# A change to a kernel

A Trainium2 kernel in raw Bass. Each change is traced through the code before it is run; then its result is given, and at the end why.

## The inputs

From the reference program:

~~~python
D_MODEL = 1024
BATCH = 1
SEQ = 256
DEPTH = 2
D_MIX = D_MODEL
HEAD_DIM = 64
A_HEADS = 6
A_DIM = A_HEADS * HEAD_DIM
IDX_HEADS = 4
IDX_DIM = 64
TOPK_MAX = 256
Q_BLOCK = 128
B_HEADS = 6
B_DK = 64
B_DV = 64
B_DIM = B_HEADS * B_DV
HGRN_CHUNK = 64
C_GROUPS = 4
C_DIM = D_MIX - A_DIM - B_DIM
C_GROUP_DIM = C_DIM // C_GROUPS
C_CHUNK = 128
ROPE_THETA = 10000.0
F_DENSE = 2816
N_EXPERTS = 8
TOP_K = 2
F_EXPERT = 3584
N_DENSE = (DEPTH + 1) // 2
N_MOE = DEPTH // 2
EPS = 1e-6
IN_WIDTHS = (A_DIM, HEAD_DIM, HEAD_DIM, IDX_HEADS * IDX_DIM, IDX_DIM, IDX_HEADS, B_HEADS * B_DK, B_HEADS * B_DK, B_HEADS * B_DV, B_HEADS * B_DV, 2 * C_DIM)
IN_DIM = sum(IN_WIDTHS)
N_HEADS = 16
HEAD_DIM_2 = D_MODEL // N_HEADS
HD = N_HEADS * HEAD_DIM_2
ROT_DIM = HEAD_DIM_2 // 4
ROPE_THETA_2 = 500000.0
N_KV_GROUPS = 2
HEADS_PER_GROUP = N_HEADS // N_KV_GROUPS
CMP_LEN = 32
CMP_STRIDE = 16
CMP_HIDDEN = 256
SLC_LEN = 64
SLC_TOPK = 16
WIN = 512
D_FF = 2816
CONV_W = 3
RMS_EPS = 1e-6
def setup_inputs(seed=0):
    out = dict(first_inputs(seed))
    for name, value in second_inputs(seed + 1).items():
        if name != "x":
            out[name + "_2"] = value
    return out
def setup_inputs(seed=0):
    import zlib
    import numpy as np
    out = dict(_drawn_inputs(seed))
    spreads = {}
    factors = {'hgrn_out_norm': 5.776,
     'gmlp_vnorm_g': 6.969,
     'gmlp_vnorm_b': 5.397,
     'gmlp_b_s': 8.0,
     'a_norm_2': 4.771,
     'a_b_f_2': 2.905,
     'a_q_gain_2': 8.0,
     'a_k_gain_2': 7.431,
     'kv_norm_2': 8.0,
     'kc_pe_2': 8.0,
     'vc_pe_2': 62.87,
     'kc_gain_2': 22.422,
     'ks_gain_2': 8.0,
     'kw_gain_2': 8.0,
     'b_norm_2': 8.0,
     'b_b_gate_2': 47.689,
     'b_q_gain_2': 8.0,
     'f_norm_2': 2.732,
     'f_conv_b_2': 5.722}
    for name, (base, spread) in spreads.items():
        noise = np.random.default_rng([zlib.crc32(name.encode()), seed]).standard_normal(out[name].shape)
        drawn = base * np.exp(spread * noise) if base else spread * noise
        out[name] = __import__('jax').numpy.asarray(drawn.astype(out[name].dtype))
    for name, factor in factors.items():
        out[name] = (out[name] * factor).astype(out[name].dtype)
    return out
~~~

## The kernel

This version passes the check below. Parts that the changes do not touch are left out, as marked.

~~~python
from contextlib import ExitStack, contextmanager
import numpy as np
import concourse.bass as bass
from concourse import mybir
F32 = mybir.dt.float32
F32R = mybir.dt.float32r
I32 = mybir.dt.int32
U32 = mybir.dt.uint32
ALU = mybir.AluOpType
ACT = mybir.ActivationFunctionType
AX = mybir.AxisListType
P = 128
D = 1024
KC = D // P
T = 256
TB = T // P
HD = 64
EPS = 1e-6
NEG = -1e30
GONE = -3e38
# ... lines 21 to 25 left out
IN_DIM = 2884
F_DENSE = 2816
N_EXPERTS, F_EXPERT = 8, 3584
HEADS2 = 16
FA_DIM = 3 * D + HEADS2
N_CMP = 15
KV_DIM = 768
NSA_DIM = D + 3 * HEADS2
MOE_SLOTS = 6 * N_EXPERTS * F_EXPERT // 512
FG = 512
NT = FG // P
# ... lines 37 to 42 left out
C_ID = 0
# ... lines 44 to 84 left out
        self.parts, self.nth, self.first, self.last, self._at = [], [], [], [], []
        n = 0
        for kind, nh, W, turn in parts:
# ... lines 88 to 112 left out
    def got(self, sem, k=1):
        self.waited[sem] = self.waited.get(sem, 0) + k
        return self._value(self.waited[sem], sem)
    def sent(self, sem, k=1):
        self.signalled[sem] = self.signalled.get(sem, 0) + k
        return self._value(self.signalled[sem], sem)
    @contextmanager
    def loop(self, n, rates):
        before = (dict(self.waited), dict(self.signalled))
# ... lines 122 to 130 left out
def build(nc, a, consts, out):
    with ExitStack() as ctx:
        def semaphore(name):
            return ctx.enter_context(nc.semaphore(name))
# ... lines 135 to 157 left out
        gain_free = semaphore("gain_free")
# ... lines 159 to 163 left out
        cmp_free = semaphore("cmp_free")
        w_used = semaphore("w_used")
# ... lines 166 to 171 left out
        x_ready = semaphore("x_ready")
# ... lines 173 to 177 left out
        heads_tr = semaphore("heads_tr")
# ... lines 179 to 207 left out
        conv_tr = semaphore("conv_tr")
        conv_sb = semaphore("conv_sb")
        raw_tr = semaphore("raw_tr")
# ... lines 211 to 217 stand in the diff
        bgate_added = semaphore("bgate_added")
        gates_sig = semaphore("gates_sig")
        lin_evac = semaphore("lin_evac")
        rows_ready = semaphore("rows_ready")
# ... lines 222 to 230 left out
        heads_ready = semaphore("heads_ready")
# ... lines 232 to 244 left out
        dup_ready = semaphore("dup_ready")
        blk_lo = semaphore("blk_lo")
        cmp_out = semaphore("cmp_out")
        kc_normed = semaphore("kc_normed")
        dve_step = semaphore("dve_step")
# ... lines 250 to 253 left out
        ld_cmp = semaphore("ld_cmp")
        ld_gain = semaphore("ld_gain")
# ... lines 256 to 260 left out
        def sb(name, shape, dt=F32):
# ... lines 262 to 266 left out
        xT_hi = sb("xT_hi", [P, KC, T], F32R)
        xT_lo = sb("xT_lo", [P, KC, T], F32R)
        aT_hi = sb("aT_hi", [P, NT, T], F32R)
        aT_lo = sb("aT_lo", [P, NT, T], F32R)
        X = sb("X", [P, TB, D])
        Zf = sb("Z", [P, TB * FA_DIM])
        mix = sb("mix", [P, TB, D])
        const = sb("const", [P, C_END])
        small = sb("small", [P, 624])
        lp = sb("lp", [P, 576])
        arena = sb("arena", [P, 11520])
        ps = ctx.enter_context(nc.psum_tensor("ps", [P, 8, 512], F32))
        ident = const[:, C_ID:C_ID + P]
        ones = const[:, C_M01 + P:C_M01 + 2 * P]
        def zrows(width):
            return Zf[:, 0:TB * width].rearrange("p (b n) -> p b n", b=TB)
        acc = Zf[:, 0:2048].rearrange("p (b n) -> p b n", b=TB)
        H = Zf[:, 2048:4096].rearrange("p (b n) -> p b n", b=TB)
# ... lines 285 to 298 left out
        rstd = sm(2)
        stat_a = sm(32)
        stat_b = sm(32)
        rowmax, negmax, rowsum, rinv = (sm(16, i=4) for _ in range(4))
        cos1, sin1 = sm(64, b=2), sm(64, b=2)
        cos2, sin2 = sm(16, b=2), sm(16, b=2)
        cosc, sinc = sm(8), sm(8)
# ... lines 306 to 327 left out
        ar = Cut(arena)
        mod = ar(3 * D, m=3)
        a1 = ar.at
        attP = ar(1024)
# ... lines 332 to 337 left out
        attP_b = ar(1024)
        idx_rel = ar(1024)
# ... lines 340 to 342 left out
        ar.at = a1
        h_QK = ar(1536)
        h_W = ar(1536, i=2)
        ar.at = a1 + 6144
# ... lines 347 to 357 left out
        ar.at = a1 + 3072
# ... lines 359 to 362 left out
        ar.at = 0
        kvT = ar(4 * T, n=4)
        kv_v = ar(512, b=2)
        kcT = ar(32, g=2)
        vcr = ar(128, rows=N_CMP, g=2)
        b2 = ar.at
        attP2 = ar(1024)
        attT2 = ar(1024)
        qa, ka = ar(TB * HEADS2 * 66, b=2), ar(TB * HEADS2 * 66, b=2)
        attP2b, attT2b = ar(1024), ar(1024)
# ... lines 373 to 380 stand in the diff
        convT = ar(44 * 4)
        conv_rows = ar(512, j=4)
# ... lines 383 to 408 stand in the diff
        both = [("heads", 4, 66, None)] * 2
        four = [("full", 4, (b + 1) * P, "only") for b in range(TB)]
        fa = Attention(both + both + four + both + four + both + four + four, count)
# ... lines 412 to 414 left out
        def twice(x, shape):
            return x.unsqueeze(2).to_broadcast(shape)
# ... lines 417 to 425 left out
        ar.at = a1
# ... lines 427 to 443 left out
        ksg, kwg, kcg = lp[:, 144:208], lp[:, 208:272], lp[:, 272:336]
        bgate = lp[:, 336:384]
        nqg = lp[:, 384:448]
        plan = []
        def rows(w, c0, nk, f0, nf):
# ... lines 449 to 457 left out
        def linears():
# ... lines 459 to 467 left out
            for n in "kv":
                w = a[f"{n}c_w1_2"]
                s[f"{n}c"] = [(8, 256, rows(w, 0, 8, 0, 256)), (8, 256, rows(w, 8, 8, 0, 256))]
            s["nsa_in"] = linear_slots(a["b_w_in_2"][0], NSA_DIM)
            s["nsa_out"] = linear_slots(a["b_w_out_2"][0], D)
            return s
# ... lines 474 to 480 stand in the diff
        def first_slot(i):
            return max(0, 6 * i - 2)
        def gate_slot(g):
            return max(0, 3 * g - 1)
        LEN, BASE = [], {}
# ... lines 486 to 495 left out
        def _(sp):
# ... lines 497 to 499 left out
            def load(src, nk, nf):
                nonlocal n
                r = n % RAW
                if n >= RAW:
                    sp.wait_ge(w_used, n - RAW + 1)
                dst = raw[:, r, 0:nk * nf].rearrange("p (k f) -> p k f", k=nk)
                sp.dma_start(dst, src).then_inc(raw_full[r], 16)
                n += 1
# ... lines 508 to 556 left out
        def _(pool):
            counts = Counts(pool)
            got, sent = counts.got, counts.sent
            def load(dst, src, sem, **how):
                pool.dma_start(dst, src, **how).then_inc(sem, 16)
# ... lines 562 to 567 left out
            def gain_row(src):
                pool.wait_ge(gain_free, got(gain_free))
                load(gain, src.partition_broadcast(P), ld_gain)
# ... lines 571 to 606 left out
            gain_row(a["a_norm_2"][0])
            def conv_params(l):
                pool.wait_ge(conv_free, got(conv_free))
                load(conv_rows[0:44, 0:3, :], a["f_conv_w_2"][l].rearrange("j (t p) -> t j p", p=P), ld_conv)
                load(conv_rows[0:44, 3, :], a["f_conv_b_2"][l].rearrange("(t p) -> t p", p=P), ld_conv)
# ... lines 612 to 623 stand in the diff
            counts = Counts(act)
            got, sent = counts.got, counts.sent
            n, stop = [0], [ROUTED]
            def split():
# ... lines 628 to 630 left out
                if k >= HI:
                    act.wait_ge(w_used, k - HI + 1)
                act.activation(w_hi[:, k % HI, 0:LEN[k]], raw[:, r, 0:LEN[k]], ACT.Copy).then_inc(w_hi_ready, 1)
                n[0] += 1
            def upto(k):
                while n[0] <= min(k, stop[0] - 1):
                    split()
            def linear(name):
                upto(BASE[name] + len(SL[name]) - 1 + HI - 1)
            def experts(to, base):
                def silu(i, k):
                    act.wait_ge(w_used, k + 1)
# ... lines 643 to 645 left out
                def act_high():
                    act.wait_ge(to.act_tr, got(to.act_tr))
                    act.activation(aT_hi[:, :, 0:P], ps[:, 2, :].rearrange("p (j t) -> p j t", j=NT),
                                   ACT.Copy).then_inc(to.act_hi, 1)
                def gathered_high(e):
                    x0 = e % 2 * P
                    act.wait_ge(to.gathered, got(to.gathered))
                    for k in range(2):
                        act.activation(xT_hi[:, 4 * k:4 * k + 4, x0:x0 + P],
                                       ps[:, 6 + k, :].rearrange("p (c t) -> p c t", c=4),
                                       ACT.Copy).then_inc(to.xg_hi_ready, 1)
                def back_columns():
                    act.wait_ge(to.back_tr, got(to.back_tr))
                    act.activation(backT, ps[:, 3, 0:T], ACT.Copy).then_inc(to.back_sb, 1)
                def expert_rows(k):
                    act.wait_ge(w_used, k + 1)
                    act.activation(e_out.rearrange("p (k n) -> p k n", k=2), ps[:, 4:6, :],
                                   ACT.Copy).then_inc(to.out_sb, 1)
# ... lines 664 to 679 left out
                upto(base + first_slot(len(GROUPS) - 1) + 5 + HI - 1)
                act_high()
# ... lines 682 to 693 stand in the diff
                    act.activation(H[:, b, :], src[:, b, :], ACT.Square, accum_out=sumsq[:, b:b + 1]).then_inc(sumsq_ready, 1)
            def root(x, times=1):
                for _ in range(times):
                    act.wait_ge(root_in, got(root_in))
                    act.activation(x, x, ACT.Sqrt).then_inc(root_out, 1)
            def norm():
                act.wait_ge(x_ready, got(x_ready))
                square_sums(X)
                root(rstd)
                to_columns()
            def attend(at, bufs, Ts, places_of, heads=()):
                heads = iter(heads)
                def exps(i):
                    _, nh, W = at.parts[i]
# ... lines 708 to 714 left out
                def copies(i):
                    kind, nh, W = at.parts[i]
# ... lines 717 to 730 left out
                def out_high(i):
                    act.wait_ge(att_out, at.scored(i))
                    o = at.outs(i) - 1
                    hi, _ = places_of(i)
# ... lines 735 to 744 left out
            def copy_heads(dst, banks, rows_):
                act.wait_ge(heads_tr, got(heads_tr))
                for k, (bank, w) in enumerate(banks):
                    act.activation(dst[0:rows_, 512 * k:512 * k + w], ps[0:rows_, bank, 0:w], ACT.Copy).then_inc(heads_sb, 1)
# ... lines 749 to 843 left out
            act.wait_ge(x_ready, got(x_ready))
# ... lines 845 to 849 left out
            for s in (sinc, cosc):
                act.activation(s[0:N_CMP, :], s[0:N_CMP, :], ACT.Sin).then_inc(sines, 1)
# ... lines 852 to 854 left out
            act.activation(stat_b, stat_b, ACT.Exp, scale=-1.0).then_inc(lf_exp, 1)
            act.wait_ge(lf_exp, sent(lf_exp))
            act.wait_ge(lf_one, got(lf_one))
            act.activation(stat_b, stat_b, ACT.Ln).then_inc(lf_ln, 1)
# ... lines 859 to 862 left out
            def conv_layer(name):
                act.wait_ge(conv_tr, got(conv_tr))
                act.activation(convT, ps[:, 7, 0:176], ACT.Copy).then_inc(conv_sb, 1)
                norm()
                dense(name, True)
# ... lines 868 to 899 stand in the diff
        @block.tensor
        def _(pe):
# ... lines 902 to 908 left out
                return [w[:, k % of, 0:LEN[k]].rearrange("p (k f) -> p k f", k=nk)
                        for w, of in ((w_hi, HI), (w_lo, RAW))]
            def three(out_, lh, ll, rh, rl, start, stop):
# ... lines 912 to 918 stand in the diff
                while i < len(slots):
                    nk, nf, _ = slots[i]
                    per = KC // nk
                    if gi >= 2:
                        pe.wait_ge(lin_evac, got(lin_evac))
                    for part in range(per):
                        hi, lo = slot(nk)
                        for k in range(nk):
                            c = part * nk + k
                            for b in range(blocks):
                                if cond:
                                    xh, xl = (x[:, c // 2, c % 2 * P:c % 2 * P + P] for x in (xT_hi, xT_lo))
                                else:
                                    xh, xl = (x[:, c, b * P:(b + 1) * P] for x in (xT_hi, xT_lo))
# ... lines 933 to 947 stand in the diff
            def attend(at, bufs, Ts, ops):
                def transposed(i):
                    kind, nh, W = at.parts[i]
# ... lines 951 to 970 left out
                def scores(i):
                    q, k, _, heads = ops[i]
                    _, nh, W = at.parts[i]
# ... lines 974 to 982 left out
                def sums(i):
                    v = ops[i][2]
                    _, nh, W = at.parts[i]
# ... lines 986 to 1012 left out
            def dense():
                def hidden(g, m):
                    hi, lo = slot(KC)
# ... lines 1016 to 1119 left out
            for l in range(2):
# ... lines 1121 to 1132 left out
                for b in range(TB):
                    W = (b + 1) * P
# ... lines 1135 to 1161 left out
                def products(level):
                    W = h_W[:, level % 2, :]
# ... lines 1164 to 1251 left out
            pe.wait_ge(heads_ready, got(heads_ready))
# ... lines 1253 to 1264 left out
            def conv_layer(l):
                pe.wait_ge(ld_conv, 32 * (l + 1))
                for j in range(4):
                    last = pe.transpose(ps[:, 7, j * 44:(j + 1) * 44], conv_rows[0:44, j, :], ident[0:44, 0:44])
                last.then_inc(conv_tr, 1)
                pe.wait_ge(conv_sb, got(conv_sb))
                to_columns(H)
                dense()
# ... lines 1273 to 1325 stand in the diff
            def nsa_blocks(hb, copied):
                g = hb // 2
                qT = nqT[hb % 2]
# ... lines 1329 to 1342 left out
        def _(dve):
# ... lines 1344 to 1347 left out
            def split():
                k = n[0]
                dve.wait_ge(w_hi_ready, got(w_hi_ready))
                dve.tensor_tensor(w_lo[:, k % RAW, 0:LEN[k]], raw[:, k % RAW, 0:LEN[k]],
                                  w_hi[:, k % HI, 0:LEN[k]].bitcast(F32), ALU.subtract).then_inc(w_lo_ready, 1)
                n[0] += 1
            def upto(k):
                while n[0] <= min(k, stop[0] - 1):
                    split()
            def step(ins):
                ins.then_inc(dve_step, 1)
                dve.wait_ge(dve_step, sent(dve_step))
            def tt(o, x, y, op):
                step(dve.tensor_tensor(o, x, y, op))
            def ts(o, x, s1, op0, s2=None, op1=None):
                if op1 is None:
                    step(dve.tensor_scalar(o, x, s1, None, op0))
                else:
# ... lines 1366 to 1372 stand in the diff
                    nk, nf, _ = slots[i]
                    per = KC // nk
# ... lines 1375 to 1394 stand in the diff
                dve.wait_ge(sumsq_ready, got(sumsq_ready, 2))
                gains[0] += 16
                dve.wait_ge(ld_gain, gains[0])
                inv_root(rstd, sumsq, D)
                scale = gain
                if adaptive:
                    stt(mod[:, 1, :], mod[:, 1, :], 1.0, gain, ALU.add, ALU.mult)
                    scale = mod[:, 1, :]
                for b in range(TB):
                    stt(H[:, b, :], X[:, b, :], rstd[:, b:b + 1], scale, ALU.mult, ALU.mult)
                    if adaptive:
                        tt(H[:, b, :], H[:, b, :], mod[:, 0, :], ALU.add)
# ... lines 1407 to 1414 stand in the diff
                    dve.wait_ge(lin_evac, sent(lin_evac))
                return evac
            def into_residual(gate):
                def evac(gi, bank, f, nf):
# ... lines 1419 to 1424 left out
                    beat().then_inc(lin_evac, 1)
                    dve.wait_ge(lin_evac, sent(lin_evac))
                return evac
            mods = [0]
            def ada(name):
# ... lines 1430 to 1432 left out
                cb = condT.unsqueeze(2).to_broadcast([P, KC, P])
                dve.tensor_tensor(xT_lo[:, 0:4, :].rearrange("p a (b m) -> p (a b) m", b=2), cb, xT_hi[:, 0:4, :].rearrange("p a (b m) -> p (a b) m", b=2).bitcast(F32), ALU.subtract).then_inc(cond_cols, 1)
# ... lines 1435 to 1438 left out
                def evac(gi, bank, f, nf):
                    dve.tensor_tensor(flat[:, f:f + nf], flat[:, f:f + nf], ps[:, bank, 0:nf], ALU.add).then_inc(lin_evac, 1)
                    dve.wait_ge(lin_evac, sent(lin_evac))
                linear(name, evac)
            def beat():
                return dve.tensor_copy(tick[:, 1:2], tick[:, 0:1])
# ... lines 1445 to 1457 left out
            def rope(x, nh, half, cos, sin, tmp, rows_=P):
                x1, x2 = x[:, :, 0:half], x[:, :, half:2 * half]
                cb = cos.unsqueeze(1).to_broadcast([rows_, nh, half])
                sb_ = sin.unsqueeze(1).to_broadcast([rows_, nh, half])
                t = [m[:, 0:nh * half].rearrange("p (h d) -> p h d", h=nh) for m in tmp]
                for o, x_, y in ((t[0], x1, cb), (t[1], x2, sb_), (t[2], x2, cb), (t[3], x1, sb_)):
                    dve.tensor_tensor(o, x_, y, ALU.mult).then_inc(dve_step, 1)
                dve.wait_ge(dve_step, sent(dve_step, 4))
                tt(x1, t[0], t[1], ALU.subtract)
                tt(x2, t[2], t[3], ALU.add)
            def attend(at, bufs, places_of, ops):
                def maxima(i):
                    _, nh, W = at.parts[i]
# ... lines 1471 to 1475 left out
                    for h in range(nh):
                        dve.tensor_tensor_reduce(
                            out=bufs[s % 3][:, h * 256:h * 256 + W],
                            in0=ps[:, 4 * (1 - s % 2) + h % 2, (h // 2) * 256:(h // 2) * 256 + W], in1=mask,
                            scale=HD ** -0.5, scalar=GONE, op0=ALU.add, op1=ALU.max,
# ... lines 1481 to 1625 left out
            def head_norm(dst, src, nh, g, rows_=P, sq=None):
                x = src
                t = sq[0:rows_, 0:nh * HD].rearrange("p (h d) -> p h d", h=nh)
                tt(t, x, x, ALU.mult)
                step(dve.tensor_reduce(stat_a[0:rows_, 0:nh], t, AX.X, ALU.add))
                inv_root(stat_a[0:rows_, 0:nh], stat_a[0:rows_, 0:nh], HD)
                tt(dst, x, stat_a[0:rows_, 0:nh].unsqueeze(2).to_broadcast([rows_, nh, HD]), ALU.mult)
                tt(dst, dst, g[0:rows_, :].unsqueeze(1).to_broadcast([rows_, nh, HD]), ALU.mult)
# ... lines 1634 to 1647 left out
            for l in range(2):
                ada(f"ada{l}0")
                beat().then_inc(x_ready, 1)
# ... lines 1651 to 1657 stand in the diff
                             cos1[:, b, :], sin1[:, b, :], rope_t)
                for i, col in enumerate((AK, IK)):
                    step(dve.tensor_copy(k_twice[:, i], twice(z[:, :, col:col + HD], [P, TB, 2, HD])))
                dve.tensor_scalar(iw_half, z[:, :, IW:IW + IDX_HEADS], IDX_HEADS ** -0.5, None, ALU.mult).then_inc(heads_ready, 1)
                dve.wait_ge(heads_ready, sent(heads_ready))
                for b in range(TB):
                    W = (b + 1) * P
# ... lines 1665 to 1854 left out
                beat().then_inc(gain_free, 1)
                dve.wait_ge(gain_free, sent(gain_free))
            beat().then_inc(x_ready, 1)
            dve.wait_ge(x_ready, sent(x_ready))
            dve.wait_ge(sumsq_ready, got(sumsq_ready, 2))
            gains[0] += 16
            dve.wait_ge(ld_gain, gains[0])
# ... lines 1862 to 1864 left out
            beat().then_inc(gain_free, 1)
            dve.wait_ge(gain_free, sent(gain_free))
# ... lines 1867 to 1871 left out
            for b in range(TB):
                angles(posf[:, b:b + 1], inv2, 8, sin2[:, b, :], cos2[:, b, :])
            angles(posf[0:N_CMP, 2:3], inv2[0:N_CMP, :], 8, sinc[0:N_CMP, :], cosc[0:N_CMP, :])
            beat().then_inc(angles_ready, 1)
            dve.wait_ge(angles_ready, sent(angles_ready))
            beat().then_inc(x_ready, 1)
# ... lines 1878 to 1884 stand in the diff
            log_sigmoid(fa_logf, fa_logf, lf_t)
            beat().then_inc(fa_logf_ready, 1)
            dve.wait_ge(fa_logf_ready, sent(fa_logf_ready))
            for src0, dst, g in ((0, qa, qg), (D, ka, kg)):
# ... lines 1889 to 1903 left out
            beat().then_inc(heads_ready, 1)
            dve.wait_ge(heads_ready, sent(heads_ready))
# ... lines 1906 to 1911 left out
            beat().then_inc(gain_free, 1)
            dve.wait_ge(gain_free, sent(gain_free))
            linear("fa_out", into_residual(False))
            def conv_layer(name):
                beat().then_inc(x_ready, 1)
                dve.wait_ge(x_ready, sent(x_ready))
# ... lines 1918 to 1922 left out
                beat().then_inc(gain_free, 1)
                dve.wait_ge(gain_free, sent(gain_free))
            conv_layer("conv0")
            beat().then_inc(cmp_free, 1)
# ... lines 1927 to 1996 stand in the diff
            def gates_of(b, hb, kind):
                return z[:, b, D + kind * HEADS2 + 4 * hb:D + kind * HEADS2 + 4 * hb + 4]
# ... lines 1999 to 2010 left out
            beat().then_inc(gain_free, 1)
            dve.wait_ge(gain_free, sent(gain_free))
# ... lines 2013 to 2037 left out
~~~

## The check

Each version is built for the chip and then run in the instruction-level simulator with its race detector on. The run must end, and the outputs must be finite and agree with the reference within bounds. A version can fail by a data race, a semaphore race, a deadlock, NaN or inf, wrong values, a read of memory that it has not written, or a refusal by the build. The simulator fills memory that was never written with NaN and refuses most reads of bytes that still belong to an earlier tile.

## Change 1, to the kernel above

~~~diff
--- before.py
+++ after.py
@@ -211,7 +211,6 @@
         raw_sb = semaphore("raw_sb")
         blk_ready = semaphore("blk_ready")
         blk_hi = semaphore("blk_hi")
-        hid_done = semaphore("hid_done")
         hid_sb = semaphore("hid_sb")
         kc_tr = semaphore("kc_tr")
         kc_sb = semaphore("kc_sb")
@@ -373,8 +372,8 @@
         fa_sq = ar(1024)
         qTb, kTb = ([Zf[:, b * FA_DIM + 1024 * i:b * FA_DIM + 1024 * (i + 1)] for i in range(2)] for b in range(2))
         ar.at = b2 + 2048
-        nq_sq = ar(1024)
-        nrope = [ar(256) for _ in range(4)]
+        attP2d = ar(1024)
+        ar(1024)
         nqT = [ar(512), ar(512)]
         attP2c, attT2c = ar(1024), ar(1024)
         ar.at = b2
@@ -383,26 +382,32 @@
         cgate = ar(1024)
         cval = ar(1024)
         ar.at = b2
-        rawdup = ar(512, b=2)
-        rawT = ar(512)
-        pe_rows = ar(128, rows=16)
-        peT = ar(16)
-        blk32 = ar(480, l=16)
-        hidT = ar(60, c=2)
-        w2c = ar(256)
+        rawdup = [ar(512, b=2) for _ in range(2)]
+        rawT = [ar(512) for _ in range(2)]
+        pe_rows = [ar(128, rows=16) for _ in range(2)]
+        peT = [ar(16) for _ in range(2)]
+        blk32 = [ar(480, l=16) for _ in range(2)]
+        hidT = [ar(60, c=2) for _ in range(2)]
+        w2c = [ar(128) for _ in range(2)]
         kc_n = ar(128, rows=N_CMP, g=2)
         kc_t = ar(128, rows=N_CMP, g=2)
-        kv_sq = ar(512)
+        kv_sq = ar(512, i=2, b=2, h=2)
         crope = [ar(16, rows=N_CMP) for _ in range(4)]
-        krope = [ar(32) for _ in range(4)]
+        krope = [ar(32, b=2, h=2) for _ in range(4)]
         ks_twice = ar(1024, i=2, b=2, g=2, s=2)
         kc_twice = ar(256, rows=N_CMP, g=2, s=2)
+        nrope = [ar(256, b=2, h=HEADS2) for _ in range(4)]
+        zk = Zf[:, 0:TB * KV_DIM].rearrange("p (b n) -> p b n", b=TB)
+        zn = Zf[:, TB * KV_DIM:TB * (KV_DIM + NSA_DIM)].rearrange("p (b n) -> p b n", b=TB)
+        gain_n = Zf[:, 5120:6144]
+        blk_hl = [[x[:, 2 * i:2 * i + 2, :].rearrange("p a t -> p (a t)")[:, 0:480] for x in (aT_hi, aT_lo)]
+                  for i in range(2)]
         def pairs_of(bank):
             return ps[:, bank:bank + 2, :].rearrange("p k n -> p (k n)")[:, 0:768]
         def halves(x, level):
             v = x.rearrange("p (n two m) -> p n two m", two=2, m=1 << level)
             return v[:, :, 0, :], v[:, :, 1, :]
-        att_bufs, fa_bufs, nsa_bufs = (attP, idx_rel, attP_b), (attP2, fa_sq, attP2b), (attP2, nq_sq, attP2c)
+        att_bufs, fa_bufs, nsa_bufs = (attP, idx_rel, attP_b), (attP2, fa_sq, attP2b), (attP2, attP2d, attP2c)
         att_T, fa_T, nsa_T = (attT, attT_b), (attT2, attT2b), (attT2, attT2c)
         count = {"all": 0, "scored": 0, "outs": 0}
         dsa = [Attention([("full", nh, (b + 1) * P, "only") for b in range(TB) for nh in (4, 2)], count) for _ in range(2)]
@@ -474,7 +479,7 @@
         SL = linears()
         N_GROUPS = F_DENSE // DG
         ORDER = ["ada00", "in0", "out0", "ada01", "ffn0", "ada10", "in1", "out1", "ada11", "over", "moe",
-                 "fa_in", "fa_out", "conv0", "kv", "kc", "vc", "nsa_in", "nsa_out", "conv1"]
+                 "fa_in", "fa_out", "conv0", "kv", "nsa_in", "kc", "vc", "nsa_out", "conv1"]
         E_GROUPS = F_EXPERT // FG
         GROUPS = [(e, g) for e in range(N_EXPERTS) for g in range(E_GROUPS)]
         LAST = len(GROUPS) - 1
@@ -612,12 +617,12 @@
                 gain_row(a["f_norm_2"][l])
             conv_params(0)
             gain_row(a["kv_norm_2"])
-            for n in "kv":
-                pool.wait_ge(cmp_free, got(cmp_free))
-                load(pe_rows, a[f"{n}c_pe_2"].rearrange("(l s) d -> l (s d)", s=2), ld_cmp)
-                load(w2c[:, 0:128].rearrange("p (c n) -> p c n", c=2),
+            load(gain_n, a["b_norm_2"][0].partition_broadcast(P), ld_gain)
+            pool.wait_ge(cmp_free, got(cmp_free))
+            for i, n in enumerate("kv"):
+                load(pe_rows[i], a[f"{n}c_pe_2"].rearrange("(l s) d -> l (s d)", s=2), ld_cmp)
+                load(w2c[i].rearrange("p (c n) -> p c n", c=2),
                      a[f"{n}c_w2_2"].rearrange("(c p) n -> p c n", p=P), ld_cmp)
-            gain_row(a["b_norm_2"][0])
             conv_params(1)
         @block.scalar
         def _(act):
@@ -682,12 +687,12 @@
                 k = base + MOE_SLOTS - 1
                 upto(k + HI - 1)
                 expert_rows(k)
-            def to_columns(first=0):
+            def to_columns(first=0, bank=0):
                 for k in range(first // 2, 4):
                     c = max(first, 2 * k)
                     act.wait_ge(tr_psum, got(tr_psum))
                     act.activation(xT_hi[:, c:2 * k + 2, :],
-                                   ps[:, k, :].rearrange("p (k t) -> p k t", k=2)[:, c - 2 * k:2, :],
+                                   ps[:, bank + k, :].rearrange("p (k t) -> p k t", k=2)[:, c - 2 * k:2, :],
                                    ACT.Copy).then_inc(xT_hi_ready, 1)
             def square_sums(src):
                 for b in range(TB):
@@ -868,32 +873,33 @@
             conv_layer("conv0")
             norm()
             linear("kv")
-            root(stat_a[:, 0:2], 4)
-            copy_heads(kvT.rearrange("p n t -> p (n t)"), [(0, 512), (1, 512)], P)
-            for n_ in "kv":
+            to_columns(bank=4)
+            root(stat_a[:, 0:8])
+            upto(BASE["nsa_in"] + 3)
+            for i in range(2):
                 act.wait_ge(raw_tr, got(raw_tr))
-                act.activation(rawT, ps[:, 2, :], ACT.Copy).then_inc(raw_sb, 1)
-                act.activation(peT, ps[:, 3, 0:16], ACT.Copy).then_inc(raw_sb, 1)
+                act.activation(rawT[i], ps[:, 4 + i, :], ACT.Copy).then_inc(raw_sb, 1)
+                act.activation(peT[i], ps[:, 6 + i, 0:16], ACT.Copy).then_inc(raw_sb, 1)
+            upto(BASE["nsa_in"] + 4)
+            copy_heads(kvT.rearrange("p n t -> p (n t)"), [(4, 512), (5, 512)], P)
+            for i in range(2):
                 act.wait_ge(blk_ready, got(blk_ready))
-                act.activation(xT_hi[:, 0:2, :].rearrange("p a t -> p (a t)")[:, 0:480],
-                                         blk32.rearrange("p l n -> p (l n)"), ACT.Copy).then_inc(blk_hi, 1)
-                linear(f"{n_}c")
-                act.wait_ge(hid_done, got(hid_done))
-                for c in range(2):
-                    ins = act.activation(hidT[:, c, :], ps[:, 4 + c, 0:2 * N_CMP], ACT.Gelu_apprx_tanh)
-                ins.then_inc(hid_sb, 1)
-                if n_ == "k":
-                    root(stat_a[0:N_CMP, 0:2])
-                    act.wait_ge(kc_tr, got(kc_tr))
-                    act.activation(kcT[:, :, 0:N_CMP],
-                                             ps[:, 7, 0:32].rearrange("p (g n) -> p g n", g=2)[:, :, 0:N_CMP],
-                                             ACT.Copy).then_inc(kc_sb, 1)
-            norm()
+                act.activation(blk_hl[i][0], blk32[i].rearrange("p l n -> p (l n)"), ACT.Copy).then_inc(blk_hi, 1)
             linear("nsa_in")
             act.wait_ge(bgate_added, got(bgate_added))
-            z = zrows(NSA_DIM)
-            act.activation(z[:, :, D:NSA_DIM], z[:, :, D:NSA_DIM], ACT.Sigmoid).then_inc(gates_sig, 1)
-            root(stat_a[:, 0:16], 2)
+            act.activation(zn[:, :, D:NSA_DIM], zn[:, :, D:NSA_DIM], ACT.Sigmoid).then_inc(gates_sig, 1)
+            linear("kc")
+            root(stat_a)
+            for i in range(2):
+                act.wait_ge(w_used, BASE["kc"] + 2 * i + 2)
+                for c in range(2):
+                    ins = act.activation(hidT[i][:, c, :], ps[:, (6, 4)[i] + c, 0:2 * N_CMP], ACT.Gelu_apprx_tanh)
+                ins.then_inc(hid_sb, 1)
+            linear("vc")
+            root(stat_b[0:N_CMP, 0:2])
+            act.wait_ge(kc_tr, got(kc_tr))
+            act.activation(kcT[:, :, 0:N_CMP], ps[:, 1, 0:32].rearrange("p (g n) -> p g n", g=2)[:, :, 0:N_CMP],
+                           ACT.Copy).then_inc(kc_sb, 1)
             attend(nsa, nsa_bufs, nsa_T, nsa_places, [(nqT[0], None), (nqT[1], None), (nqT[0], 7), (nqT[1], 14)])
             linear("nsa_out")
             conv_layer("conv1")
@@ -912,7 +918,7 @@
                 pe.matmul(out_, lh, rh, start=start, stop=False)
                 pe.matmul(out_, lh, rl, start=False, stop=False)
                 return pe.matmul(out_, ll, rh, start=False, stop=stop)
-            def linear(name, blocks=TB, cond=False):
+            def linear(name, blocks=TB, cond=False, between={}):
                 f = gi = 0
                 slots = SL[name]
                 i = 0
@@ -933,15 +939,17 @@
                                 last = three(ps[:, 2 * (gi % 2) + b, 0:nf], xh, xl, hi[:, k, :], lo[:, k, :],
                                              c == 0, c == KC - 1)
                         last.then_inc(w_used, 1)
+                    if gi in between:
+                        between[gi]()
                     i += per
                     gi += 1
                 got(lin_evac, min(2, gi))
-            def to_columns(src, first=0):
+            def to_columns(src, first=0, bank=0):
                 pe.wait_ge(rows_ready, got(rows_ready))
                 for k in range(first // 2, 4):
                     for c in range(max(first, 2 * k), 2 * k + 2):
                         for b in range(TB):
-                            last = pe.transpose(ps[:, k, (c % 2) * T + b * P:(c % 2) * T + (b + 1) * P],
+                            last = pe.transpose(ps[:, bank + k, (c % 2) * T + b * P:(c % 2) * T + (b + 1) * P],
                                                 src[:, b, c * P:(c + 1) * P], ident)
                     last.then_inc(tr_psum, 1)
                 pe.wait_ge(xT_ready, got(xT_ready, 4 - first // 2))
@@ -1273,53 +1281,53 @@
             conv_layer(0)
             to_columns(H)
             linear("kv")
-            z = zrows(KV_DIM)
-            pe.wait_ge(heads_ready, got(heads_ready))
-            for i in range(4):
-                for b in range(TB):
-                    last = pe.transpose(ps[:, i // 2, (i % 2) * T + b * P:(i % 2) * T + (b + 1) * P],
-                                        ks_twice[:, i // 2, b, i % 2].rearrange("p s d -> p (s d)"), ident)
-            last.then_inc(heads_tr, 1)
+            to_columns(H, bank=4)
+            def raw_columns():
+                pe.wait_ge(dup_ready, got(dup_ready))
+                pe.wait_ge(ld_cmp, 64)
+                for i in range(2):
+                    for g in range(2):
+                        for b in range(TB):
+                            pe.transpose(ps[:, 4 + i, g * T + b * P:g * T + (b + 1) * P],
+                                         rawdup[i][:, b, g * P:(g + 1) * P], ident)
+                    pe.transpose(ps[:, 6 + i, 0:16], pe_rows[i], ident[0:16, 0:16]).then_inc(raw_tr, 1)
+            def key_columns():
+                pe.wait_ge(heads_ready, got(heads_ready))
+                pe.wait_ge(raw_sb, got(raw_sb, 4))
+                for i in range(4):
+                    for b in range(TB):
+                        last = pe.transpose(ps[:, 4 + i // 2, (i % 2) * T + b * P:(i % 2) * T + (b + 1) * P],
+                                            ks_twice[:, i // 2, b, i % 2].rearrange("p s d -> p (s d)"), ident)
+                last.then_inc(heads_tr, 1)
+            linear("nsa_in", between={0: raw_columns, 1: key_columns})
+            z = zn
             pe.wait_ge(heads_sb, got(heads_sb, 2))
-            for i, name in enumerate("kv"):
-                pe.wait_ge(dup_ready, got(dup_ready))
-                for g in range(2):
-                    for b in range(TB):
-                        pe.transpose(ps[:, 2, g * T + b * P:g * T + (b + 1) * P], rawdup[:, b, g * P:(g + 1) * P], ident)
-                pe.wait_ge(ld_cmp, 32 * (i + 1))
-                pe.transpose(ps[:, 3, 0:16], pe_rows, ident[0:16, 0:16]).then_inc(raw_tr, 1)
+            for i in range(2):
                 pe.wait_ge(blk_lo, got(blk_lo))
-                bh, bl = (x[:, 0:2, :].rearrange("p a t -> p (a t)")[:, 0:480].rearrange("p (l n) -> p l n", l=16)
-                          for x in (xT_hi, xT_lo))
+                bh, bl = (x.rearrange("p (l n) -> p l n", l=16) for x in blk_hl[i])
                 for part in range(2):
                     hi, lo = slot(8)
                     for c in range(2):
                         for k in range(8):
                             lpair = 8 * part + k
-                            last = three(ps[:, 4 + c, 0:2 * N_CMP], hi[:, k, c * P:(c + 1) * P],
+                            last = three(ps[:, (6, 4)[i] + c, 0:2 * N_CMP], hi[:, k, c * P:(c + 1) * P],
                                          lo[:, k, c * P:(c + 1) * P], bh[:, lpair, :], bl[:, lpair, :],
                                          lpair == 0, lpair == 15)
-                    if part == 0:
-                        last.then_inc(w_used, 1)
-                last.then_inc(hid_done, 1)
+                    last.then_inc(w_used, 1)
+            pe.wait_ge(lin_evac, got(lin_evac, 0))
+            for i in range(2):
                 pe.wait_ge(hid_sb, got(hid_sb))
                 for g in range(2):
                     for c in range(2):
-                        last = pe.matmul(ps[0:N_CMP, 6, g * HD:(g + 1) * HD], hidT[:, c, g * N_CMP:(g + 1) * N_CMP],
-                                         w2c[:, c * HD:(c + 1) * HD], start=c == 0, stop=c == 1)
-                        if g == c == 0:
-                            last.then_inc(w_used, 1)
+                        last = pe.matmul(ps[0:N_CMP, 2 * i, g * HD:(g + 1) * HD], hidT[i][:, c, g * N_CMP:(g + 1) * N_CMP],
+                                         w2c[i][:, c * HD:(c + 1) * HD], start=c == 0, stop=c == 1)
                 last.then_inc(cmp_out, 1)
-                if name == "k":
-                    pe.wait_ge(kc_normed, got(kc_normed))
-                    for g in range(2):
-                        last = pe.transpose(ps[:, 7, g * 16:g * 16 + N_CMP],
-                                            kc_twice[:, g].rearrange("p s d -> p (s d)"), ident[0:N_CMP, 0:N_CMP])
-                    last.then_inc(kc_tr, 1)
-                    pe.wait_ge(kc_sb, got(kc_sb))
-            to_columns(H)
-            linear("nsa_in")
-            z = zrows(NSA_DIM)
+            pe.wait_ge(kc_normed, got(kc_normed))
+            for g in range(2):
+                last = pe.transpose(ps[:, 1, g * 16:g * 16 + N_CMP],
+                                    kc_twice[:, g].rearrange("p s d -> p (s d)"), ident[0:N_CMP, 0:N_CMP])
+            last.then_inc(kc_tr, 1)
+            pe.wait_ge(kc_sb, got(kc_sb))
             pe.wait_ge(heads_ready, got(heads_ready))
             def nsa_rows(hb):
                 return [lambda h, b: z[:, b, (2 * hb + h) * P:(2 * hb + h + 1) * P]]
@@ -1366,7 +1374,7 @@
                     step(dve.tensor_scalar(o, x, s1, s2, op0, op1))
             def stt(o, x, s, y, op0, op1):
                 step(dve.scalar_tensor_tensor(o, x, s, y, op0, op1))
-            def linear(name, evac):
+            def linear(name, evac, between={}):
                 f = gi = i = 0
                 slots = SL[name]
                 while i < len(slots):
@@ -1375,20 +1383,24 @@
                     upto(BASE[name] + i + per - 1 + 2)
                     dve.wait_ge(w_used, BASE[name] + i + per)
                     evac(gi, 2 * (gi % 2), f, nf)
+                    if gi in between:
+                        between[gi]()
                     f += nf
                     i += per
                     gi += 1
-            def to_columns(first=0):
+            def to_columns(first=0, bank=0):
                 for k in range(first // 2, 4):
                     c = max(first, 2 * k)
                     dve.wait_ge(xT_hi_ready, got(xT_hi_ready))
                     dve.tensor_tensor(xT_lo[:, c:2 * k + 2, :],
-                                      ps[:, k, :].rearrange("p (k t) -> p k t", k=2)[:, c - 2 * k:2, :],
+                                      ps[:, bank + k, :].rearrange("p (k t) -> p k t", k=2)[:, c - 2 * k:2, :],
                                       xT_hi[:, c:2 * k + 2, :].bitcast(F32), ALU.subtract).then_inc(xT_ready, 1)
-            def inv_root(o, x, width):
+            def inv_root(o, x, width, overlapped=None):
                 ts(o, x, 1.0 / width, ALU.mult, EPS, ALU.add)
                 dve.reciprocal(o, o).then_inc(root_in, 1)
                 dve.wait_ge(root_in, sent(root_in))
+                if overlapped:
+                    overlapped()
                 dve.wait_ge(root_out, got(root_out))
             gains = [0]
             def norm(adaptive):
@@ -1407,8 +1419,7 @@
                 beat().then_inc(rows_ready, 1)
                 dve.wait_ge(rows_ready, sent(rows_ready))
                 to_columns()
-            def into_rows(width):
-                z = zrows(width)
+            def into_rows(z):
                 def evac(gi, bank, f, nf):
                     step(dve.tensor_copy(z[:, 0, f:f + nf], ps[:, bank, 0:nf]))
                     dve.tensor_copy(z[:, 1, f:f + nf], ps[:, bank + 1, 0:nf]).then_inc(lin_evac, 1)
@@ -1651,7 +1662,7 @@
                 dve.wait_ge(x_ready, sent(x_ready))
                 norm(True)
                 z = zrows(IN_DIM)
-                linear(f"in{l}", into_rows(IN_DIM))
+                linear(f"in{l}", into_rows(zrows(IN_DIM)))
                 for b in range(TB):
                     for c0, nh in ((AQ, 7), (IQ, 5)):
                         rope(z[:, b, c0:c0 + nh * HD].rearrange("p (h d) -> p h d", h=nh), nh, 32,
@@ -1878,7 +1889,7 @@
             dve.wait_ge(x_ready, sent(x_ready))
             dve.wait_ge(sines, got(sines, 4))
             norm(False)
-            linear("fa_in", into_rows(FA_DIM))
+            linear("fa_in", into_rows(zrows(FA_DIM)))
             z = zrows(FA_DIM)
             tt(fa_logf, z[:, :, 3 * D:FA_DIM], bf_b.unsqueeze(1).to_broadcast([P, TB, HEADS2]), ALU.add)
             lf_t = stat_b.rearrange("p (b h) -> p b h", b=2)
@@ -1927,70 +1938,90 @@
             dve.wait_ge(cmp_free, sent(cmp_free))
             beat().then_inc(x_ready, 1)
             dve.wait_ge(x_ready, sent(x_ready))
+            gains[0] += 16
             norm(False)
-            linear("kv", into_rows(KV_DIM))
-            z = zrows(KV_DIM)
-            for i, (c0, g) in enumerate(((256, ksg), (512, kwg))):
-                for b in range(TB):
-                    x = z[:, b, c0:c0 + P].rearrange("p (h d) -> p h d", h=2)
-                    head_norm(x, x, 2, g, sq=kv_sq)
-                    rope(x, 2, 8, cos2[:, b, :], sin2[:, b, :], krope)
-                    step(dve.tensor_copy(ks_twice[:, i, b], twice(x, [P, 2, 2, HD])))
+            for b in range(TB):
+                stt(H[:, b, :], X[:, b, :], rstd[:, b:b + 1], gain_n, ALU.mult, ALU.mult)
+            beat().then_inc(rows_ready, 1)
+            linear("kv", into_rows(zk))
+            to_columns(bank=4)
+            def blocked_rows(x, h):
+                return x.rearrange("p b (h d) -> p b h d", h=h)
+            def rope_of(x, cos, sin, tmp):
+                shape = [P, TB, x.shape[2], 8]
+                cb, sb_ = (y.unsqueeze(2).to_broadcast(shape) for y in (cos, sin))
+                x1, x2 = x[:, :, :, 0:8], x[:, :, :, 8:16]
+                for o, x_, y in ((tmp[0], x1, cb), (tmp[1], x2, sb_), (tmp[2], x2, cb), (tmp[3], x1, sb_)):
+                    dve.tensor_tensor(o, x_, y, ALU.mult).then_inc(dve_step, 1)
+                dve.wait_ge(dve_step, sent(dve_step, 4))
+                tt(x1, tmp[0], tmp[1], ALU.subtract)
+                tt(x2, tmp[2], tmp[3], ALU.add)
+            for i in range(2):
+                for side in range(2):
+                    step(dve.tensor_copy(
+                        rawdup[i].rearrange("p b (g s d) -> p b g s d", g=2, s=2)[:, :, :, side, :],
+                        blocked_rows(zk[:, :, i * P:(i + 1) * P], 2)))
+            beat().then_inc(dup_ready, 1)
+            keys = [blocked_rows(zk[:, :, c0:c0 + P], 2) for c0 in (256, 512)]
+            for i, x in enumerate(keys):
+                tt(kv_sq[:, i], x, x, ALU.mult)
+            step(dve.tensor_reduce(stat_a[:, 0:8], kv_sq.rearrange("p i b h d -> p (i b h) d"), AX.X, ALU.add))
+            def values():
+                for kind, c0 in enumerate((384, 640)):
+                    step(dve.tensor_copy(kv_v[:, :, kind * P:(kind + 1) * P], zk[:, :, c0:c0 + P]))
+            inv_root(stat_a[:, 0:8], stat_a[:, 0:8], HD, values)
+            for i, (x, g) in enumerate(zip(keys, (ksg, kwg))):
+                scale = stat_a[:, 4 * i:4 * i + 4].rearrange("p (b h) -> p b h", b=TB)
+                tt(x, x, scale.unsqueeze(3).to_broadcast([P, TB, 2, HD]), ALU.mult)
+                tt(x, x, g.unsqueeze(1).unsqueeze(1).to_broadcast([P, TB, 2, HD]), ALU.mult)
+                rope_of(x, cos2, sin2, krope)
+                for side in range(2):
+                    step(dve.tensor_copy(ks_twice[:, i, :, :, side, :], x))
             beat().then_inc(heads_ready, 1)
-            dve.wait_ge(heads_ready, sent(heads_ready))
-            for kind, c0 in enumerate((384, 640)):
-                step(dve.tensor_copy(kv_v[:, :, kind * P:(kind + 1) * P], z[:, :, c0:c0 + P]))
-            for i, name in enumerate("kv"):
-                for g in range(2):
-                    for s in range(2):
-                        step(dve.tensor_copy(rawdup[:, :, g * P + s * HD:g * P + (s + 1) * HD],
-                                           z[:, :, i * P + g * HD:i * P + (g + 1) * HD]))
-                beat().then_inc(dup_ready, 1)
-                dve.wait_ge(dup_ready, sent(dup_ready))
-                dve.wait_ge(raw_sb, got(raw_sb, 2))
-                for s in range(2):
-                    part = slice(s * HD, (s + 1) * HD)
-                    for g in range(2):
-                        src = rawT[part, g * T:(g + 1) * T].rearrange("p (n l s) -> p s l n", l=8, s=2)[:, s, :, :]
+            def blocks():
+                dve.wait_ge(raw_sb, got(raw_sb, 4))
+                for i in range(2):
+                    for side in range(2):
+                        part = slice(side * HD, (side + 1) * HD)
+                        src = rawT[i][part, :].rearrange("p (g n l s) -> p s l g n", g=2, l=8, s=2)[:, side]
                         for half in range(2):
-                            o = blk32[part, 8 * half:8 * half + 8, g * N_CMP:(g + 1) * N_CMP]
-                            tt(o, src[:, :, half:half + N_CMP],
-                               peT[part, 8 * half:8 * half + 8].unsqueeze(2).to_broadcast([HD, 8, N_CMP]), ALU.add)
-                beat().then_inc(blk_ready, 1)
-                dve.wait_ge(blk_ready, sent(blk_ready))
-                dve.wait_ge(blk_hi, got(blk_hi))
-                bh, bl = (x[:, 0:2, :].rearrange("p a t -> p (a t)")[:, 0:480] for x in (xT_hi, xT_lo))
-                dve.tensor_tensor(bl, blk32.rearrange("p l n -> p (l n)"), bh.bitcast(F32), ALU.subtract).then_inc(blk_lo, 1)
-                dve.wait_ge(blk_lo, sent(blk_lo))
-                upto(BASE[f"{name}c"] + 1 + 2)
-                dve.wait_ge(w_used, BASE[f"{name}c"] + 2)
+                            o = blk32[i][part, 8 * half:8 * half + 8, :].rearrange("p l (g n) -> p l g n", g=2)
+                            w = peT[i][part, 8 * half:8 * half + 8].unsqueeze(2).unsqueeze(2)
+                            tt(o, src[:, :, :, half:half + N_CMP], w.to_broadcast([HD, 8, 2, N_CMP]), ALU.add)
+                    beat().then_inc(blk_ready, 1)
+                for i in range(2):
+                    dve.wait_ge(blk_hi, got(blk_hi))
+                    dve.tensor_tensor(blk_hl[i][1], blk32[i].rearrange("p l n -> p (l n)"),
+                                      blk_hl[i][0].bitcast(F32), ALU.subtract).then_inc(blk_lo, 1)
+            linear("nsa_in", into_rows(zn), between={0: blocks})
+            z = zn
+            dve.tensor_tensor(z[:, :, D:NSA_DIM], z[:, :, D:NSA_DIM], bgate.unsqueeze(1).to_broadcast([P, TB, 3 * HEADS2]), ALU.add).then_inc(bgate_added, 1)
+            q = blocked_rows(z[:, :, 0:D], HEADS2)
+            tt(mix[:, :, :], z[:, :, 0:D], z[:, :, 0:D], ALU.mult)
+            step(dve.tensor_reduce(stat_a, mix[:, :, :].rearrange("p b (h d) -> p (b h) d", d=HD), AX.X, ALU.add))
+            upto(BASE["vc"] + 1)
+            inv_root(stat_a, stat_a, HD)
+            for b in range(TB):
+                scale = stat_a[:, HEADS2 * b:HEADS2 * b + HEADS2]
+                tt(q[:, b], q[:, b], scale.unsqueeze(2).to_broadcast([P, HEADS2, HD]), ALU.mult)
+                tt(q[:, b], q[:, b], nqg.unsqueeze(1).to_broadcast([P, HEADS2, HD]), ALU.mult)
+            rope_of(q, cos2, sin2, nrope)
+            upto(BASE["vc"] + 1 + 2)
+            dve.wait_ge(cmp_out, got(cmp_out))
+            o6 = [ps[0:N_CMP, 2 * i, 0:P].rearrange("p (g d) -> p g d", g=2) for i in range(2)]
+            step(dve.tensor_copy(kc_n, o6[0]))
+            tt(kc_t, kc_n, kc_n, ALU.mult)
+            stat_c = stat_b[0:N_CMP, 0:2]
+            step(dve.tensor_reduce(stat_c, kc_t, AX.X, ALU.add))
+            def values_compressed():
                 dve.wait_ge(cmp_out, got(cmp_out))
-                o6 = ps[0:N_CMP, 6, 0:P].rearrange("p (g d) -> p g d", g=2)
-                if name == "k":
-                    step(dve.tensor_copy(kc_n, o6))
-                    head_norm(kc_n, kc_n, 2, kcg, N_CMP, kc_t.rearrange("p g d -> p (g d)"))
-                    rope(kc_n, 2, 8, cosc[0:N_CMP, :], sinc[0:N_CMP, :], crope, N_CMP)
-                    step(dve.tensor_copy(kc_twice, twice(kc_n, [N_CMP, 2, 2, HD])))
-                    beat().then_inc(kc_normed, 1)
-                    dve.wait_ge(kc_normed, sent(kc_normed))
-                    dve.wait_ge(kc_sb, got(kc_sb))
-                    beat().then_inc(cmp_free, 1)
-                    dve.wait_ge(cmp_free, sent(cmp_free))
-                else:
-                    step(dve.tensor_copy(vcr, o6))
-            beat().then_inc(gain_free, 1)
-            dve.wait_ge(gain_free, sent(gain_free))
-            beat().then_inc(x_ready, 1)
-            dve.wait_ge(x_ready, sent(x_ready))
-            norm(False)
-            linear("nsa_in", into_rows(NSA_DIM))
-            z = zrows(NSA_DIM)
-            dve.tensor_tensor(z[:, :, D:NSA_DIM], z[:, :, D:NSA_DIM], bgate.unsqueeze(1).to_broadcast([P, TB, 3 * HEADS2]), ALU.add).then_inc(bgate_added, 1)
-            dve.wait_ge(bgate_added, sent(bgate_added))
-            for b in range(TB):
-                x = z[:, b, 0:D].rearrange("p (h d) -> p h d", h=HEADS2)
-                head_norm(x, x, HEADS2, nqg, sq=nq_sq)
-                rope(x, HEADS2, 8, cos2[:, b, :], sin2[:, b, :], nrope)
+                step(dve.tensor_copy(vcr, o6[1]))
+            inv_root(stat_c, stat_c, HD, values_compressed)
+            tt(kc_n, kc_n, stat_c.unsqueeze(2).to_broadcast([N_CMP, 2, HD]), ALU.mult)
+            tt(kc_n, kc_n, kcg[0:N_CMP, :].unsqueeze(1).to_broadcast([N_CMP, 2, HD]), ALU.mult)
+            rope(kc_n, 2, 8, cosc[0:N_CMP, :], sinc[0:N_CMP, :], crope, N_CMP)
+            step(dve.tensor_copy(kc_twice, twice(kc_n, [N_CMP, 2, 2, HD])))
+            beat().then_inc(kc_normed, 1)
             beat().then_inc(heads_ready, 1)
             dve.wait_ge(heads_ready, sent(heads_ready))
             dve.wait_ge(gates_sig, got(gates_sig))
~~~

### Trace

1. Hunks in order.
- `hid_done` is dropped.
- `nq_sq` becomes `attP2d`; `nrope` moves.
- Compression buffers are doubled; `zk`, `zn`, `gain_n` (views of `Zf`) and `blk_hl` (views of `aT_hi`/`aT_lo`) appear.
- `ORDER` puts `nsa_in` before `kc`, `vc`.
- Pool: `gain_n` loaded on `ld_gain`; one `cmp_free` wait; four `ld_cmp` loads.
- ACT: `to_columns` takes `bank`; the NSA sequence is rewritten.
- PE: `between`, `bank`, `raw_columns` (banks 4-7), `key_columns` (4, 5), block products in (6,7) and (4,5), outputs in 0 and 2, transpose in 1.
- DVE: `linear(between)`, `inv_root(overlapped)`, `into_rows(z)`, the rewritten NSA part.

2. Arena. From `b2`: rawdup ends at 1024, rawT 2048, pe_rows 2304, peT 2336, blk32 3296, hidT 3416, w2c 3672, kc_n 3800, kc_t 3928, kv_sq 4440, crope 4504, krope 4632, ks_twice 5656, kc_twice 5912, nrope 6936. `b2` is 1024+512+32+128 = 1696, so the end is 8632 of 11520. It fits, and `kvT`, `kv_v`, `kcT`, `vcr` lie below `b2`.

3. Does attention overwrite a live compression buffer? `attP2d` covers 2048-3072, `nqT` 4096-5120, `attP2c` 5120-6144, `attT2c` 6144-7168. `kc_twice` lies under `attP2c`, and the old DVE wait on `kc_sb` is gone. PE still runs `pe.wait_ge(kc_sb, got(kc_sb))` before the head transposes and scores, and DVE fills the third buffer from later scores. `ks_twice` under `nqT` is read before `heads_tr`. The RoPE temporaries end before `heads_ready`. Ordered.

4. `Zf`. `zk` is 0-1536, `zn` 1536-3680, `H` 2048-4096, `gain_n` 5120-6144 of 6176. `zn` overlaps `H`. `H` is last read by the second `to_columns`; DVE writes `zn` after `w_used` from `nsa_in`, issued by PE after those transposes. The TensorE page says matmuls complete in program order, and DVE also saw `xT_hi_ready` behind `tr_psum`. `zk` misses `H`, so KV evacuation cannot damage the second normalized copy.

5. Is `gain_n` loaded too early? It follows `gain_row(a["kv_norm_2"])`, whose `gain_free` comes from the end of `conv_layer("conv0")`, after `fa_out`. The printed conv0 views are 0-4096. Lines 285-298 are left out and may name others. DVE adds 16 before `norm(False)`, which adds another 16, so its wait covers both DMAs in full. One release and one `gain_row` vanish together, so `gain_free` stays matched.

6. Two normalizations. The second `stt` rewrites `H` after DVE has consumed all four `xT_hi_ready`, hence after the first transposes. PE does `linear("kv")`, then transposes to 4-7. Banks 0-3 for `nsa_in`: does `got(lin_evac, min(2, gi))`, which only counts, leave KV unread? PE waits four `xT_ready`, which DVE sends after the whole of its `linear("kv", ...)`. That closes it. ACT overwrites `xT_hi` only behind `tr_psum`, after the KV matmuls.

7. Slots. `HI`, `RAW` and `linear_slots` are unprinted. MoE has six slots per 512-column group, suggesting 2048 elements, so `nsa_in` would be 2+2+1 slots, base B, and `kc` B+5. The old code had ACT wait for `root_in` right after `linear("kv")` while DVE split two slots beyond it, so `HI` is at least 3.
First group: DVE needs `upto(B+3)`; ACT supplies it in `upto(BASE["nsa_in"] + 3)`, needing `w_used` at most B+1. PE uses B and B+1, then `raw_columns`. ACT copies to `raw_sb` 4, takes B+4 (`w_used` at most B+2, met by group 0), then waits `heads_tr`.
Middle group: PE has B+2 and B+3 already split, so it reaches `key_columns`; `heads_ready` was sent before `nsa_in`. DVE sits in `blocks`, which needs `raw_sb` and `blk_hi`; ACT reaches `blk_hi` after `copy_heads`. No cycle.
Last group: PE waits for evacuation 0, sent before `blocks`; B+4 is split when DVE returns and does `upto(B+5)`.

8. The `kc`/`vc` tail. Let K = B+5. ACT's `linear("nsa_in")` supplies K+1 with HI = 3; DVE's last `upto(B+6)` matches. DVE sends `bgate_added`, then needs K+3; ACT gives it in `linear("kc")` after `w_used` K+1, i.e. the first `kc` slot, already split. Both `vc` slots are then split before `inv_root`. ACT's roots run `stat_a` then `stat_b`, the order of DVE's calls. ACT's waits K+2 and K+4 match two increments per product. DVE's `upto(K+5)` is met by ACT's `linear("vc")`, after both GELUs. Then `cmp_out`, root, `kc_normed`, `kc_tr`, `kc_sb`. It ends.

9. PSUM. Writing 4-7 in `raw_columns` follows `xT_ready`, after the ACT and DVE reads. `key_columns` waits `raw_sb` 4. Products into 6,7 follow that, and 4,5 follow `heads_sb` 2; GELU on 6,7 runs beside `vc` on 4,5. Outputs in 0 and 2 follow `pe.wait_ge(lin_evac, got(lin_evac, 0))`, where the count holds all three evacuations. In bank 0 the two `g` groups run one after the other, so the second start flag clears bits of a finished sum, as the PSUM page allows.

10. Semaphores and loads. `ld_cmp` is awaited at 64 for four loads. `raw_tr`, `blk_ready`, `blk_hi` and `blk_lo` are sent twice and taken twice. `kc_normed` once, `cmp_out` twice. `cmp_free` has one Pool wait and the one kept increment. No wait on `hid_done` remains in the printed lines.

11. Shapes and values. `kv_sq` is [P,2,2,2,64], reduced to eight numbers in i,b,h order; `4 * i:4 * i + 4` selects b,h. `rope_of` uses [P,2,2,8] or [P,2,16,8], matching `krope` and `nrope`. The block source has l step 2, g step 256, n step 16, with `half` shifting n: index 16(n+half)+2l+side, the old one. `blk32` columns stay g*15+n. Operands have at most three free dimensions beside the partition. `mix` as scratch is free after `fa_out`, and ACT's sigmoid touches columns disjoint from the DVE square.

12. Removed DVE waits. Is a DVE result read by DVE without a wait? Most arithmetic still goes through `tt`, `stt` or `step`, and `rope_of` waits for its four multiplies; after `bgate_added`, `gates_sig` returns through ACT. The exception is `beat().then_inc(kc_normed, 1)` directly followed by `beat().then_inc(heads_ready, 1)`: both write `tick[:, 1:2]` with no wait between. It is a write after write on one in-order engine, of copies of one source, and no printed line reads that cell. The VectorE page warns of stale read-after-write; the Trainium skill does not say that two such writes can swap. Whether the detector objects is not settled by printed lines.

13. Weighing. No certain fault was found. The open points are the adjacent `beat` writes and `Zf` views in left-out lines. The riskiest new access is the `zn` evacuation over `H`, closed by `dve.wait_ge(w_used, BASE[name] + i + per)` behind the transposes. A pass is the likelier forecast, with a data race as the main alternative.

Verdict before the run: it passes the check (chance of passing: 70 in 100).

### Result

The version failed with a data race.

~~~text
RaceCondition: Single-core race (core 0)
WRITE(small) without proper synchronization with prior op WRITE(small) which is DVE instruction #1793, but this WRITE is only synchronized with DVE instructions through #1792.
Prior Instruction I-28934 : DVE TensorCopy wait:S[dve_step]>=778 out=[dt.float32@small_set+312:[[624, 128], [1, 1]]] in=[dt.float32@small_set+311:[[624, 128], [1, 1]]]  update:S[kc_normed]++1
Current Instruction I-28935 : DVE TensorCopy out=[dt.float32@small_set+312:[[624, 128], [1, 1]]] in=[dt.float32@small_set+311:[[624, 128], [1, 1]]]  update:S[heads_ready]++1
~~~

## Why change 1 failed

Another version passed the same check. Against the failing version:

~~~diff
--- before.py
+++ after.py
@@ -1943,6 +1943,7 @@
             for b in range(TB):
                 stt(H[:, b, :], X[:, b, :], rstd[:, b:b + 1], gain_n, ALU.mult, ALU.mult)
             beat().then_inc(rows_ready, 1)
+            dve.wait_ge(rows_ready, sent(rows_ready))
             linear("kv", into_rows(zk))
             to_columns(bank=4)
             def blocked_rows(x, h):
@@ -1962,6 +1963,7 @@
                         rawdup[i].rearrange("p b (g s d) -> p b g s d", g=2, s=2)[:, :, :, side, :],
                         blocked_rows(zk[:, :, i * P:(i + 1) * P], 2)))
             beat().then_inc(dup_ready, 1)
+            dve.wait_ge(dup_ready, sent(dup_ready))
             keys = [blocked_rows(zk[:, :, c0:c0 + P], 2) for c0 in (256, 512)]
             for i, x in enumerate(keys):
                 tt(kv_sq[:, i], x, x, ALU.mult)
@@ -1978,6 +1980,7 @@
                 for side in range(2):
                     step(dve.tensor_copy(ks_twice[:, i, :, :, side, :], x))
             beat().then_inc(heads_ready, 1)
+            dve.wait_ge(heads_ready, sent(heads_ready))
             def blocks():
                 dve.wait_ge(raw_sb, got(raw_sb, 4))
                 for i in range(2):
@@ -1989,6 +1992,7 @@
                             w = peT[i][part, 8 * half:8 * half + 8].unsqueeze(2).unsqueeze(2)
                             tt(o, src[:, :, :, half:half + N_CMP], w.to_broadcast([HD, 8, 2, N_CMP]), ALU.add)
                     beat().then_inc(blk_ready, 1)
+                    dve.wait_ge(blk_ready, sent(blk_ready))
                 for i in range(2):
                     dve.wait_ge(blk_hi, got(blk_hi))
                     dve.tensor_tensor(blk_hl[i][1], blk32[i].rearrange("p l n -> p (l n)"),
@@ -2022,6 +2026,7 @@
             rope(kc_n, 2, 8, cosc[0:N_CMP, :], sinc[0:N_CMP, :], crope, N_CMP)
             step(dve.tensor_copy(kc_twice, twice(kc_n, [N_CMP, 2, 2, HD])))
             beat().then_inc(kc_normed, 1)
+            dve.wait_ge(kc_normed, sent(kc_normed))
             beat().then_inc(heads_ready, 1)
             dve.wait_ge(heads_ready, sent(heads_ready))
             dve.wait_ge(gates_sig, got(gates_sig))
~~~

The message names two DVE `TensorCopy` instructions. I-28934 updates `kc_normed` and I-28935 updates `heads_ready`; both write `small_set+312`. They are the adjacent lines `beat().then_inc(kc_normed, 1)` and `beat().then_inc(heads_ready, 1)`, since every `beat()` is `dve.tensor_copy(tick[:, 1:2], tick[:, 0:1])`.

I-28934 waits for `S[dve_step]>=778`, so DVE is synchronized through #1792. It is itself #1793, and no wait for it precedes I-28935. The deciding rule comes from the message: a second DVE write to the same bytes must follow a wait or an explicit drain that covers the first.

The fifth hunk's `dve.wait_ge(kc_normed, sent(kc_normed))` supplies that wait and removes the reported race. After the other unawaited beats, `step` waits or a round trip through ACT come before the next beat. Those fit the message's "through" count, and the report is about the later pair.

Likely only the checker objects. Both copies have the same source, and no printed line reads `tick[:, 1:2]`. The ScalarE/VectorE queues are strict FIFO in the Trainium skill's PSUM page, and `kc_twice` was already awaited by `step`. The effect on a chip was not run.

The trace in hindsight. Step 12 found the exact pair, `beat().then_inc(kc_normed, 1)` followed by `beat().then_inc(heads_ready, 1)`, with the right shared cell and no wait between. It then went wrong by weighing identical data and an in-order engine as if the check judged outcomes. Step 13 made the race only the alternative, at 70 for a pass.

The printed code hinted at what the detector needs. Adjacent beats in the passing kernel are separated by a wait on the first one's semaphore: `beat().then_inc(angles_ready, 1)`, then `dve.wait_ge(angles_ready, sent(angles_ready))`, then the next beat. The removed block had the same guard, `dve.wait_ge(kc_normed, sent(kc_normed))`, and `step` waits after each DVE instruction that it wraps. Step 12 looked at the removed waits without asking what this one had protected.

The other doubt, `Zf` views against `gain_n`, stands unchanged in the passing version, which the check accepted.

To carry over. When a change drops a same-engine wait after a signalling instruction, look at what the next instruction writes: two adjacent writes of one scratch cell on the DVE with no wait between them are reported as a race by this check, even when they write the same value and no printed line reads it.
